# A change to a kernel

A Trainium2 kernel in raw Bass. Each change is traced through the code before it is run; then its result is given, and at the end why.

## The inputs

From the reference program:

~~~python
D_MODEL = 1024
BATCH = 1
SEQ = 2048
DEPTH = 1
DEC_BATCH = 8
DEC_SEQ = 1
PAST_LEN = 4096
PAGE_SIZE = 128
N_META = 16
D_MIX = D_MODEL
D_ATT = D_MIX // 2
D_RNN = D_MIX - D_ATT
HEAD_DIM = 64
N_ATT_HEADS = D_ATT // HEAD_DIM
N_RNN_BLOCKS = 8
RNN_BLOCK = D_RNN // N_RNN_BLOCKS
RNN_CONV = 4
RG_C = 8.0
D_FF = 11 * D_MODEL // 4
FFN_CONV = 3
Q_BLOCK = 128
EPS = 1e-6
ATT_SCALE = HEAD_DIM ** -0.5
FORGET_BIAS_LO = 2.0
FORGET_BIAS_HI = 6.0
D_IN = 3 * D_ATT + N_ATT_HEADS + 2 * D_RNN
SPLIT_IDX = (D_ATT, 2 * D_ATT, 3 * D_ATT, 3 * D_ATT + N_ATT_HEADS, 3 * D_ATT + N_ATT_HEADS + D_RNN)
kernel_name = 'fox_rglru_hymba_decode_step'
~~~

The reference program's inputs, by name, type and shape:

~~~text
x_prompt: float32 [1, 2048, 1024]
x_sample: float32 [8, 1, 1024]
cache_k: float32 [1, 320, 128, 8, 64]
cache_v: float32 [1, 320, 128, 8, 64]
cache_logf: float32 [1, 320, 128, 8]
state_rnn_h: float32 [1, 8, 512]
state_rnn_conv: float32 [1, 8, 3, 512]
state_ffn_conv: float32 [1, 8, 2, 2816]
page_table: int32 [8, 32]
meta_tokens: float32 [16, 1024]
norm_mix: float32 [1, 1024]
w_in: float32 [1, 1024, 2568]
b_forget: float32 [1, 8]
rnn_conv_w: float32 [1, 4, 512]
rnn_conv_b: float32 [1, 512]
w_rg_a: float32 [1, 8, 64, 64]
b_rg_a: float32 [1, 512]
w_rg_x: float32 [1, 8, 64, 64]
b_rg_x: float32 [1, 512]
rg_lambda: float32 [1, 512]
norm_att_out: float32 [1, 512]
norm_rnn_out: float32 [1, 512]
w_out: float32 [1, 1024, 1024]
norm_ffn: float32 [1, 1024]
w_ffn_up: float32 [1, 1024, 5632]
ffn_conv_w: float32 [1, 3, 2816]
ffn_conv_b: float32 [1, 2816]
w_ffn_down: float32 [1, 2816, 1024]
norm_final: float32 [1024]
~~~

## The kernel

This version passes the check below. Parts that the changes do not touch are left out, as marked.

~~~python
from contextlib import ExitStack
import numpy as np
import concourse.bass as bass
from concourse import mybir
F32 = mybir.dt.float32
F32R = mybir.dt.float32r
BF16 = mybir.dt.bfloat16
I32 = mybir.dt.int32
ALU = mybir.AluOpType
ACT = mybir.ActivationFunctionType
AX = mybir.AxisListType
P = 128
DM = 1024
KC = DM // P
DATT = 512
DRNN = 512
NH = 8
# ... lines 18 to 24 left out
NMETA = 16
# ... lines 26 to 29 left out
SEQ = 2048
TPR = NMETA + SEQ
NS = 8
TP = 2080
NB = 5
BW = TP // NB
NT = 17
TAIL = TP - (NT - 1) * P
# ... lines 38 to 161 left out
def build(nc, a, out):
    ctx = ExitStack()
    with ctx:
# ... lines 165 to 222 left out
        FD = sb("FD", [P, NT, 2 * NH], F32, m1f)
# ... lines 224 to 263 left out
        earlier = Vpg[:, 0].rearrange("p b n -> p (b n)")
# ... lines 265 to 304 left out
        gfin = sb("gfin", [P, DM], F32, m4)
        yr = sb("yr", [P, 4], F32, m4)
        yq = sb("yq", [P, 4, KC], F32, m4)
# ... lines 308 to 313 left out
        YT = sb("YT", [P, 4, DM], F32, m4)
# ... lines 315 to 323 left out
        PS = ctx.enter_context(nc.psum_tensor("PS", [P, 8, 512], F32))
# ... lines 325 to 366 left out
        go = sem("go")
# ... lines 368 to 448 left out
        y_tp = sem("y_tp")
        y_tk = sem("y_tk")
        y_sq = sem("y_sq")
        y_rc = sem("y_rc")
        y_nm = sem("y_nm")
        y_st = sem("y_st")
        block = ctx.enter_context(nc.Block())
        @block.sync
        def _(e):
# ... lines 458 to 460 left out
            e.dma_start(xin[0:NMETA, 0], a["meta_tokens"]).then_inc(x_first, 16)
            e.dma_start(xin[NMETA:P, 0], a["x_prompt"][0][0:P - NMETA, :]).then_inc(x_ld[0], 16)
            for t in range(1, NXI):
                e.dma_start(xin[:, t], a["x_prompt"][0][t * P - NMETA:(t + 1) * P - NMETA, :]).then_inc(x_ld[t], 16)
# ... lines 465 to 472 left out
            e.dma_start(xin[0:NMETA, 0], a["x_prompt"][0][SEQ - NMETA:SEQ, :]).then_inc(x_ld[0], 16)
            e.dma_start(xin[NMETA:NMETA + NS, 0], a["x_sample"][:, 0, :]).then_inc(x_last, 16)
# ... lines 475 to 488 left out
            def fetch_values(h, v):
                e.dma_start(VA[:, v, 0:16, 0:HD], vrows[0:SEQ, bass.ds(h * HD, HD)].rearrange("(t p) d -> p t d", p=P))\
                    .then_inc(va_ld[v], 16)
                e.dma_start(VA[0:NMETA, v, 16, 0:HD], vrows[SEQ:TPR, bass.ds(h * HD, HD)]).then_inc(va_ld[v], 16)
# ... lines 493 to 509 left out
            def fetch_keys(s, g):
                e.wait_ge(kpp, 16 * s + g - 3)
                e.sem_inc(go, 1)
                fetch_pages("cache_k", Kpg, kg_ld, s, g)
            def fetch_cached_values(s, g):
                e.wait_ge(vd, 16 * s + g + 1)
                e.sem_inc(go, 1)
                fetch_pages("cache_v", Vpg, vg_ld, s, g)
            def sync_head(i, u, order, more):
                for what, n in order:
# ... lines 520 to 523 left out
                    if what == "values" and more:
                        e.wait_ge(pv, 51 * i + 1)
                        e.sem_inc(go, 1)
                        fetch_values(i + 1, 1 - u)
                    if what == "head" and more > 1:
                        e.wait_ge(prep, 7 * i + 14)
                        e.sem_inc(go, 1)
                        e.wait_ge(dec, i + 3)
                        e.sem_inc(go, 1)
                        fetch_head(i + 2)
                    if what == "query" and more > 1:
                        e.wait_ge(kf, 4 * i + 5)
                        e.sem_inc(go, 1)
# ... lines 537 to 595 left out
            def fetch_v(m, u):
                src = a["w_out"][m] if m < 8 else a["w_up"][(m - 8) // 2, m % 2]
                e.dma_start(VR[:, u], src).then_inc(v_ld[u], 16)
            def fetch_norm(n):
                src = mixT.rearrange("(k p) n -> p k n", p=P)
                if n == 9:
                    e.dma_start(MF[:, 0:4, 9 * HB:TPR], src[:, 0:4, 9 * HB:TPR]).then_inc(mix_ld[n], 16)
                    e.dma_start(MF[:, 4:8, 9 * HB:TP], src[:, 4:8, 9 * HB:TP]).then_inc(mix_ld[n], 16)
                else:
                    e.dma_start(MF[:, :, cols(n, HB)], src[:, :, cols(n, HB)]).then_inc(mix_ld[n], 16)
            def fetch_x2_rows(n, half):
                b, s = n - 10, n % NRS
                src = x2T.rearrange("(k p) n -> p k n", p=P)
# ... lines 609 to 614 left out
                e.dma_start(NR[:, s, 4 * half:4 * half + 4], src[:, 4 * half:4 * half + 4, cols(b, HB)])\
# ... lines 616 to 665 left out
            def fetch_down(n, oc, h):
                if not (isinstance(n, int) and n < 2):
                    e.wait_ge(d_lo, n - 1)
                e.dma_start(DR[:, h], a["w_down"][oc, h]).then_inc(dr_ld[h], 16)
# ... lines 670 to 678 left out
            def fetch_x2(n, oc, j, v):
                if not (isinstance(n, int) and n < 2):
                    e.wait_ge(y_tp, n)
                e.dma_start(YX[:, v], x2T[bass.ds(oc * P, P), cols(j)]).then_inc(yx_ld[v], 16)
# ... lines 683 to 691 left out
            for j in range(NB):
                def sync_pair(i, last=False, fills=((), (), (), ())):
                    n, oc = 16 * j + 4 * i, 2 * i
                    ahead = not (last and j == NB - 1)
                    for c in range(4):
                        if c < 2:
                            fetch_down(n + c + 2, oc + 1, c)
                        elif ahead:
                            fetch_down(n + c + 2, 0 if last else oc + 2, c - 2)
                        if c == 1:
                            fetch_x2(8 * j + oc + 1, oc + 1, j, 1)
                        if c == 3 and ahead:
                            fetch_x2(8 * j + oc + 2, 0 if last else oc + 2, j + 1 if last else j, 0)
# ... lines 705 to 707 left out
                if j == 0:
# ... lines 709 to 715 left out
                    fetch_x2(1, 1, 0, 1)
                    e.dma_start(gfin[:], a["norm_final"][0].partition_broadcast(P)).then_inc(nf_ld, 16)
                    fetch_down(4, 2, 0)
                    fetch_down(5, 2, 1)
                    fetch_x2(2, 2, 0, 0)
                    sync_pair(1)
                else:
                    with e.Fori(0, 2) as i:
# ... lines 724 to 729 stand in the diff
            pool.inc(e.memset(identF[:], 0.0))
            pool.inc(e.memset(epsT[:], EPS))
            pool.settle()
            pool.inc(e.affine_select(out=identF[:], in_=identF[:], compare_op=ALU.not_equal, fill=1.0, base=0,
                                     pattern=[[-1, P]], channel_multiplier=1))
            for m in (identB, maskQ, maskK, onesF, triu, rh0, attS):
                pool.inc(e.memset(m[:], 1.0 if m in (onesF, triu) else 0.0))
            pool.settle()
# ... lines 738 to 745 left out
            def split_w(n, use, u):
# ... lines 747 to 749 left out
                e.sem_inc(go, 1)
# ... lines 751 to 757 left out
            for q in range(4):
                d = slice(q * PAGES, (q + 1) * PAGES)
                pool.inc(e.tensor_tensor(prior[d, d], triu[d, d], identF[d, d], ALU.subtract))
            e.wait_ge(x_tp, NT - NXI)
            e.memset(xin[0:TAIL, 0], 0.0).then_inc(x_pad, 1)
# ... lines 763 to 785 left out
            def prepare(i, v, first=0, last=7):
                own = 7 * i
                K = K0 if i == 0 else Kst2[:]
                if first == 0:
                    e.wait_ge(st_ld, 80 * i + 64)
                for n in range(first, last):
                    e.wait_ge(prep, own + n)
                    e.sem_inc(go, 1)
# ... lines 794 to 808 left out
            def pool_products(s, v, first, last):
                for g in range(first, last):
# ... lines 811 to 817 left out
                    e.sem_inc(go, 1)
                    e.tensor_tensor(prod[:, g % 4], Kpg[:, g % 4], qb[:, v].unsqueeze(1).to_broadcast([P, 2, DATT]),
# ... lines 820 to 876 left out
            e.wait_ge(kpp, 16 * NS)
# ... lines 878 to 880 left out
            def gain_v(m, u):
# ... lines 882 to 884 left out
                e.sem_inc(go, 1)
                gain = gains[:, 0:KC] if isinstance(m, int) and m < 8 else gains[:, KC:2 * KC]
                e.tensor_tensor(VR[:, u], VR[:, u], gain.unsqueeze(2).to_broadcast([P, KC, P]), ALU.mult)                    .then_inc(v_gn, 1)
            def halve_v(m, u):
# ... lines 889 to 893 left out
                e.sem_inc(go, 1)
# ... lines 895 to 909 left out
            def square(k, j, s, first):
# ... lines 911 to 913 left out
                else:
# ... lines 915 to 917 left out
                    e.tensor_tensor(R2[:, cols(j)], R2[:, cols(j)], sqt[:], ALU.add).then_inc(x2_acc, 1)
# ... lines 919 to 964 left out
        def _(e):
# ... lines 966 to 968 left out
            ):
                e.dma_start(dst, src).then_inc(c_ld, 16)
            act0 = Steps(e, a0)
            def mean_square(t, rows=P):
# ... lines 973 to 978 left out
                e.activation(st0[0:rows, s, 1:2], st0[0:rows, s, 0:1], ACT.Sqrt, bias=epsT[0:rows],
                             scale=1.0 / DM).then_inc(x_sq, 1)
            def empty(t, rows=P):
# ... lines 982 to 986 left out
                e.activation(XH[:, :, t * P:t * P + rows], nrm[:, :, 0:rows], ACT.Copy).then_inc(x_ev, 1)
                e.activation(xst[:, u, :, 0:rows], raw[:, :, 0:rows], ACT.Copy).then_inc(x_ev, 1)
# ... lines 989 to 1002 left out
            e.dma_start(rh0[:, :, 0:NS], a["rnn_h"]).then_inc(c_ld, 16)
# ... lines 1004 to 1006 left out
            def take_tail(ev, slot, stored):
                e.wait_ge(t_pe, ev + 2)
                e.wait_ge(t_st[slot], stored + 1)
                e.activation(TS[0:TAIL, slot, 0], PS[0:TAIL, 5, 0:P], ACT.Copy).then_inc(t_ev, 1)
                e.wait_ge(t_ev, ev + 2)
            lp = out["logf_prompt"][0, 0]
            def store_pair(c, forget=False):
                for j in range(NB):
                    store_block(2 * c + 1, j, xrT[bass.ds(c * P, P), :], z_st)
                    if forget and j == 0:
                        e.wait_ge(l_ax, 1)
                        e.activation(FE[:], FE[:], ACT.Exp, scale=-1.0).then_inc(l_ex, 1)
                    if forget and j == 2:
                        e.wait_ge(f_dv, 2)
                        e.dma_start(lp[0:SEQ, :].rearrange("(t p) h -> p t h", p=P), FL[:, 0:16]).then_inc(f_st, 16)
                        e.dma_start(lp[SEQ:TPR, :], FL[0:NMETA, 16]).then_inc(f_st, 16)
                        e.dma_start(out["logf_sample"][0, :, 0, :], FL[NMETA:NMETA + NS, 16]).then_inc(f_st, 16)
                take_tail(c, 0, 32 * c)
                e.dma_start(out["rnn_conv_prompt"][0, 0][:, bass.ds(c * P, P)],
                            TS[NMETA - 3:NMETA, 0, 0]).then_inc(t_st[0], 16)
                e.dma_start(out["rnn_conv_sample"][0][:, 2, bass.ds(c * P, P)],
                            TS[NMETA:NMETA + NS, 0, 0]).then_inc(t_st[0], 16)
                if forget:
# ... lines 1030 to 1032 left out
                    e.activation(sp[:, :, 2], sp[:, :, 1], ACT.Exp, scale=-1.0).then_inc(l_ex, 1)
# ... lines 1034 to 1044 left out
            def take_rows(ev, slot, stored, j, kv, c):
# ... lines 1046 to 1048 left out
                e.activation(TS[0:TAIL, slot, 3], PS[0:TAIL, 5, 3 * P:4 * P], ACT.Copy).then_inc(t_ev, 1)
# ... lines 1050 to 1056 left out
                if j == NB - 1:
                    e.dma_start(one_k[kv][:, f], TS[NMETA:NMETA + NS, slot, 3]).then_inc(t_st[slot], 16)
            def take_states(ev, slot, stored, c):
                e.wait_ge(t_pe, ev + 2)
                e.wait_ge(t_st[slot], stored + 1)
                e.activation(TS[0:TP - TPR + 1, slot, 0], PS[0:TP - TPR + 1, 5, 0:P], ACT.Copy).then_inc(t_ev, 1)
# ... lines 1063 to 1065 left out
                e.dma_start(out["rnn_h_sample"][0][:, f], TS[1:1 + NS, slot, 0]).then_inc(t_st[slot], 16)
            for i in range(2):
# ... lines 1068 to 1073 left out
                for u in range(2):
# ... lines 1075 to 1091 left out
                    e.dma_start(qrow[:, bass.ds(c * P, P)], TS[NMETA:NMETA + NS, slot, 0]).then_inc(t_st[slot], 16)
                    for j in range(NB):
# ... lines 1094 to 1097 left out
                        e.sem_inc(go, 1)
# ... lines 1099 to 1105 left out
                        e.sem_inc(go, 1)
                        e.activation(RW[:, cols(j)], RT[:, 1], ACT.Tanh, bias=sp[:, bass.ds(c, 1), 0],
                                     scale=sp[:, bass.ds(c, 1), 0]).then_inc(r_act, 1)
                        e.activation(RA[:, cols(j)], RT[:, 1], ACT.Exp, bias=sp[:, bass.ds(c, 1), 6],
                                     scale=sp[:, bass.ds(c, 1), 6]).then_inc(r_act, 1)
# ... lines 1111 to 1114 left out
                    e.activation(RW[:], RW[:], ACT.Sqrt, scale=0.25).then_inc(r_act, 1)
# ... lines 1116 to 1126 left out
            e.activation(KA[0:HD, 0], K0[0:HD], ACT.Copy).then_inc(prep, 1)
# ... lines 1128 to 1137 left out
            for g in range(2):
                for b in range(2):
                    e.wait_ge(lf_tp, 8 * g + b + 1)
                    e.activation(xtp[:, 512 * b:512 * b + 512], PS[:, b, :], ACT.Copy).then_inc(lf_ev, 1)
                for b in range(2):
                    e.wait_ge(lf_tp, 8 * g + b + 3)
                    e.activation(earlier[:, 512 * b:512 * b + 512], PS[:, 4 + b, :], ACT.Copy).then_inc(lf_ev, 1)
                for b in range(2):
                    e.wait_ge(lf_tp, 8 * g + b + 5)
                    e.activation(earlT[:, 512 * b:512 * b + 512], PS[:, 6 + b, :], ACT.Copy).then_inc(lf_ev, 1)
                for b in range(2):
                    e.wait_ge(lf_tp, 8 * g + b + 7)
                    e.activation(cwith[:, 4 * b:4 * b + 4, 4 * g:4 * g + 4],
                                 PS[:, 4 + b, :].rearrange("p (h s g) -> p h s g", h=4, g=PAGES), ACT.Copy).then_inc(lf_ev, 1)
            def sample_exp(s, v):
                e.wait_ge(kf, 4 * s + 5)
                e.sem_inc(go, 1)
# ... lines 1155 to 1194 left out
            def act_head(i, u, plan):
                for t, (j, kt, q0, n, kr) in enumerate(TILES):
# ... lines 1197 to 1199 left out
                    e.activation(PT[0:kr, t % 3, 0:n], PS[0:kr, (u + t) % 2, 0:n], ACT.Exp, scale=0.125).then_inc(ex, 1)
                    for what, n in plan[t - 1] if t else ():
# ... lines 1202 to 1208 left out
                        if what == "evict last":
# ... lines 1210 to 1228 left out
            e.wait_ge(de, NS)
# ... lines 1230 to 1236 left out
            def norm_root(n):
# ... lines 1238 to 1240 left out
                e.activation(NG[:, n % 2], PS[:, 5, 0:QW], ACT.Sqrt, bias=epsT[:], scale=2 / DM).then_inc(nrs, 1)
            def norm_high(n):
                c = cols(n, HB)
                e.wait_ge(nst, n + 1)
                e.activation(MH[:, :, c], MF[:, :, c], ACT.Copy).then_inc(nhi, 1)
            def x2_root(j):
                e.wait_ge(nmm, 10 + j + 1)
                e.activation(R2[:, cols(j)], PS[:, 5 + j % 2, 0:BW], ACT.Sqrt, bias=epsT[:], scale=1 / DM)\
                    .then_inc(nrs, 1)
            def x2_high(n):
                e.wait_ge(nr_ld[n % NRS], rows_landed(n))
                e.wait_ge(u_mm, 35 + (n - 10) // 2 + 1)
                e.activation(MH[:, :, cols(n - 10, HB)], NR[:, n % NRS], ACT.Copy).then_inc(nhi, 1)
# ... lines 1254 to 1285 left out
            def act_up(i, u):
# ... lines 1287 to 1290 left out
                for j in range(NB):
# ... lines 1292 to 1294 left out
                    if j == 1:
                        e.wait_ge(tt_pe, f + 2)
                        e.wait_ge(tt_st[u], 32 * i + 1)
                        e.activation(TT[:, u], PS[0:TAIL, 7, 0:P], ACT.Copy).then_inc(tt_ev, 1)
                        e.wait_ge(tt_ev, f + 2)
                        e.dma_start(out["ffn_conv_prompt"][0, 0][:, bass.ds(f * P, P)], TT[NMETA - 2:NMETA, u])\
                            .then_inc(tt_st[u], 16)
                        e.dma_start(out["ffn_conv_sample"][0][:, 1, bass.ds(f * P, P)], TT[NMETA:NMETA + NS, u])\
# ... lines 1303 to 1311 left out
            rows_of = [(m * P, w) for m, w in ((0, P), (1, P), (2, P), (3, TAIL))]
            def split_down(n, h):
# ... lines 1314 to 1316 left out
                e.activation(DH[h][:], DR[:, h], ACT.Copy).then_inc(d_hi, 1)
            def inner_high(j, q):
                f = FH * j + q
                e.wait_ge(gr_ld[f % NGR], inner_landed(f))
                if f >= RING:
                    e.wait_ge(dk, 176 * (j - 1) + (FH * 14 + 2 * (q - 5) + 2 if q >= 5 else 0))
                e.activation(GH[:, f % RING], GR[f % NGR], ACT.Copy).then_inc(gg_hi, 1)
            def take_sum(n, oc, v):
# ... lines 1325 to 1332 stand in the diff
                for m in range(3):
                    e.activation(ysq[:, m], src[:, m], ACT.Square, accum_out=yq[:, m, one])
                e.activation(ysq[0:TAIL, 3], src[0:TAIL, 3], ACT.Square, accum_out=yq[0:TAIL, 3, one]).then_inc(y_tk, 1)
            def final_root(j):
                e.wait_ge(y_rc, 3 * j + 1)
                e.activation(yr[:, 0:3], yr[:, 0:3], ACT.Sqrt, bias=epsT[:], scale=1.0 / DM)
                e.activation(yr[0:TAIL, 3:4], yr[0:TAIL, 3:4], ACT.Sqrt, bias=epsT[0:TAIL], scale=1.0 / DM)\
                    .then_inc(y_sq, 1)
            def final_store(j):
                yp = out["y_prompt"][0]
                for m, (o, w) in enumerate(rows_of):
                    e.wait_ge(y_nm, 4 * j + m + 2)
                    t = j * BW + o - NMETA
                    lo = max(0, -t)
                    hi = min(w, SEQ - t)
                    e.dma_start(yp[t + lo:t + hi, :], YT[lo:hi, m]).then_inc(y_st, 16)
                    if hi < w:
                        e.dma_start(out["y_sample"][:, 0, :], YT[hi:hi + NS, m]).then_inc(y_st, 16)
# ... lines 1351 to 1358 left out
            for j in range(NB):
                def act_pair(i, first=False, last=False, fills=((), (), (), ())):
                    n, oc = 16 * j + 4 * i, 8 * j + 2 * i
                    for c in range(4):
                        if not (j == NB - 1 and last and c == 3) and not (j == 0 and first and c < 2):
                            split_down(n + c + 1, (c + 1) % 2)
                        if c == 1 and not (first and j == 0):
                            take_sum(oc - 1, 7 if first else 2 * i - 1, 1)
                            if first:
                                final_root(j - 1)
# ... lines 1369 to 1375 stand in the diff
                            for q in fills[c]:
                                inner_high(j + 1, q)
                act_pair(0, first=True)
                act_pair(1)
                act_pair(2, fills=FILLS[0])
# ... lines 1381 to 1387 stand in the diff
            for s in tt_st:
                e.wait_ge(s, 16 * FC + 1)
            e.wait_ge(f_st, 96)
        @block.vector
        def _(e):
            e.wait_ge(c_ld, 16 * 5)
            def normalise(t, rows=P):
                s = t % NXI
# ... lines 1396 to 1398 left out
                e.reciprocal(st0[0:rows, s, 2:3], st0[0:rows, s, 1:2]).then_inc(d0, 1)
# ... lines 1400 to 1402 left out
            def low(t, rows=P):
# ... lines 1404 to 1406 left out
                c = slice(t * P, t * P + rows)
# ... lines 1408 to 1411 left out
            for t in range(NT):
                if t + 2 < NT:
                    normalise(t + 2, P if t + 2 < NT - 1 else TAIL)
                low(t, P if t < NT - 1 else TAIL)
            g_steps = Steps(e, dv)
            def half_log1p(z, t, p):
                g_steps.inc(e.tensor_scalar(t, z, 2.0, None, ALU.add))
                g_steps.settle()
                g_steps.inc(e.reciprocal(t, t))
# ... lines 1421 to 1426 left out
                for k in (15, 13, 11, 9, 7, 5, 3):
                    g_steps.settle()
                    g_steps.inc(e.scalar_tensor_tensor(out=p, in0=p, scalar=1.0 / k, in1=t, op0=ALU.add, op1=ALU.mult))
                g_steps.settle()
                g_steps.inc(e.scalar_tensor_tensor(out=p, in0=p, scalar=1.0, in1=z, op0=ALU.add, op1=ALU.mult))
# ... lines 1432 to 1438 left out
            hi, lo = FD[:, :, 0:NH], FD[:, :, NH:2 * NH]
            def log_forget():
# ... lines 1441 to 1443 left out
                e.scalar_tensor_tensor(out=FE[:], in0=FW[:], scalar=-2.0, in1=logit, op0=ALU.mult, op1=ALU.add)\
# ... lines 1445 to 1449 left out
                e.scalar_tensor_tensor(out=FL[:], in0=FL[:], scalar=-2.0, in1=FW[:], op0=ALU.mult, op1=ALU.add)\
                    .then_inc(f_dv, 1)
            def decay_sums():
# ... lines 1453 to 1456 left out
                for h in range(NH):
                    g_steps.inc(e.tensor_tensor_scan(FE[:, 1:NT, h], onesF[:, 0:NT - 1], FT[:, 0:NT - 1, h], 0.0,
                                                     ALU.mult, ALU.add))
                g_steps.settle()
                g_steps.inc(e.tensor_tensor(FE[:], FE[:], within, ALU.add))
                g_steps.settle()
                g_steps.inc(e.tensor_scalar(hi.bitcast(F32R), FE[:], -8.0, None, ALU.mult))
                g_steps.settle()
                e.scalar_tensor_tensor(out=lo.bitcast(F32R), in0=FE[:], scalar=-8.0, in1=hi, op0=ALU.mult,
# ... lines 1466 to 1487 left out
            g_steps.inc(e.tensor_reduce(fsel[:], identF[:].rearrange("p (c n) -> p n c", c=4)[:, 0:NH], AX.X, ALU.add))
# ... lines 1489 to 1492 left out
            for j in range(NB):
                e.wait_ge(g_mm, j + 1)
                e.tensor_scalar(RX[:, 3 + j * BW:3 + (j + 1) * BW], PS[:, FORGET_BANKS[j], 0:BW], bf[:, 0:1], None, ALU.add)\
# ... lines 1496 to 1506 left out
            g_steps.inc(e.scalar_tensor_tensor(out=sp[:, :, 0], in0=sp[:, :, 4], scalar=4.0, in1=sp[:, :, 5],
                                               op0=ALU.mult, op1=ALU.add))
# ... lines 1509 to 1516 left out
            for i in range(2):
                for u in range(2):
# ... lines 1519 to 1525 left out
                    smp = slice(TPR, TPR + NS)
                    for j in range(NB):
# ... lines 1528 to 1533 left out
                        if j == 0:
                            e.wait_ge(r_ld, 16 * c + 16)
                            e.wait_ge(r_act, 22 * c + 1)
                            g_steps.inc(e.tensor_scalar(r[:], x[:, 0:TP], tap(0), tap(4), ALU.mult, ALU.add))
                            g_steps.settle()
                        elif j < 4:
                            g_steps.inc(e.scalar_tensor_tensor(out=r[:], in0=x[:, j:j + TP], scalar=tap(j), in1=r[:],
                                                               op0=ALU.mult, op1=ALU.add))
                            g_steps.settle()
                        else:
# ... lines 1544 to 1551 left out
                            e.scalar_tensor_tensor(out=r[:, smp], in0=x[:, 3 + TPR:3 + TPR + NS], scalar=tap(3),
                                                   in1=r[:, smp], op0=ALU.mult, op1=ALU.add).then_inc(r_conv, 1)
# ... lines 1554 to 1559 left out
                    for j in range(NB):
# ... lines 1561 to 1566 left out
                        e.scalar_tensor_tensor(out=x[:, 3 + j * BW:3 + (j + 1) * BW], in0=RT[:, 0], scalar=1.0,
                                               in1=r[:, cols(j)], op0=ALU.add, op1=ALU.mult).then_inc(r_u, 1)
# ... lines 1569 to 1603 left out
            def piece_max(i, p, banks):
                qt, pc, k0, n, rows, _ = PIECES[p]
                e.wait_ge(mm_mx, 45 * i + p + 1)
                e.tensor_reduce(MP[0:rows, qt, pc:pc + 1], PS[0:rows, banks[p % len(banks)], 0:n], AX.X, ALU.max).then_inc(mx, 1)
                if p == len(PIECES) - 1:
                    e.wait_ge(mx, 45 * i + 45)
                    e.tensor_reduce(MX[:], MP[:], AX.X, ALU.max).then_inc(nm, 1)
                    e.wait_ge(nm, 2 * i + 1)
                    e.tensor_scalar(NM[:, :, HD].bitcast(F32R), MX[:], -1.0, None, ALU.mult).then_inc(nm, 1)
            def page_scores(s, v, g):
                e.wait_ge(kpp, 16 * s + g + 1)
                e.tensor_reduce(sc[:, v, 1 + 2 * g:3 + 2 * g, :], prod[:, g % 4].rearrange("p b (h d) -> p b h d", d=HD), AX.X,
                                ALU.add).then_inc(kd, 1)
            def new_bias(g):
# ... lines 1618 to 1621 left out
                e.tensor_tensor(cb[0:1, own, 0, :], cnew[0:1, own], PS[0:1, 6, 0:4 * NH].rearrange("p (h s) -> p s h", s=4),
                                ALU.add).then_inc(cb_ok, 1)
# ... lines 1624 to 1636 left out
            def scores_end(s, v):
# ... lines 1638 to 1644 left out
                e.tensor_reduce(scw[0:1, v, 0, :], knb[:, v].rearrange("p (h d) -> p h d", d=HD), AX.X, ALU.add).then_inc(kf, 1)
# ... lines 1646 to 1649 left out
                e.tensor_reduce(mloc[:, v], sc[:, v].rearrange("p g h -> p h g"), AX.X, ALU.max).then_inc(kf, 1)
            def sample_top(s, bank):
                e.wait_ge(mr, 2 * s + 2)
                e.tensor_reduce(mtop[:], PS[0:NH, bank, 0:P], AX.X, ALU.max).then_inc(kq, 1)
# ... lines 1654 to 1660 left out
            def sample_sums(s, v):
                e.wait_ge(de, s + 1)
                e.tensor_reduce(dsum[:, v], sc[:, v].rearrange("p g h -> p h g"), AX.X, ALU.add).then_inc(dn, 1)
                e.wait_ge(dn, 2 * s + 1)
                e.tensor_copy(dwide[:, v].rearrange("p (a h) -> p a h", h=NH),
                              dsum[:, v].unsqueeze(1).to_broadcast([P, P // NH, NH])).then_inc(dn, 1)
            def dve_head(i, u, plan):
                def invert(i, rows, w):
                    e.wait_ge(rd_ld, 48 * i + 16)
                    e.reciprocal(RD[0:rows, 1, 0:w], RD[0:rows, 0, 0:w]).then_inc(rd, 1)
# ... lines 1671 to 1706 left out
            def sample_invert(s):
                e.wait_ge(df, s + 2)
                e.reciprocal(dinv[:], PS[:, 7, 0:1]).then_inc(od_s, 1)
            def sample_divide(s):
# ... lines 1711 to 1714 left out
                e.sem_inc(go, 1)
                e.scalar_tensor_tensor(out=od[:], in0=PS[:, 7, :], scalar=dinv[:, 0:1], in1=headmask[:],
                                       op0=ALU.mult, op1=ALU.mult).then_inc(od_s, 1)
            def sample_keep(s):
                e.wait_ge(av, s + 1)
                e.tensor_copy(attS[:, :, bass.ds(s, 1)], PS[:, 7, 0:4].unsqueeze(2)).then_inc(at_s, 1)
# ... lines 1721 to 1725 left out
            at = slice((NB - 1) * BW, TPR)
            e.wait_ge(pv, 51 * NH + 1)
            e.reciprocal(AO[HD:HD + 1, 0, 0:LASTP], PS[HD:HD + 1, 4 + NB % 2, 0:LASTP]).then_inc(rd, 1)
# ... lines 1729 to 1733 left out
            e.wait_ge(at_s, NS + 1)
            e.wait_ge(on, 5 * NH + 5)
            e.wait_ge(kf, 4 * NS + 1)
            e.wait_ge(dn, 2 * NS)
# ... lines 1738 to 1741 left out
            def norm_invert(n):
                e.wait_ge(nrs, n + 1)
                e.reciprocal(NG[:, n % 2], NG[:, n % 2]).then_inc(nrc, 1)
            def norm_apply(n):
# ... lines 1746 to 1748 left out
                e.tensor_tensor(x, x, gain.unsqueeze(2).to_broadcast([P, 2, KC // 2, HB]), ALU.mult).then_inc(nst, 1)
# ... lines 1750 to 1754 left out
            def add_first_residual(k):
# ... lines 1756 to 1758 left out
                e.tensor_tensor(XS[:, s], XS[:, s], PS[:, s, 0:BW], ALU.add).then_inc(u_ev, 1)
            def add_residual(m, j):
                e.wait_ge(u_mm, 5 * m + j + 1)
                e.wait_ge(xs_ld[j], 16 * m + 16)
                e.tensor_tensor(XS[:, j], XS[:, j], PS[:, j, 0:BW], ALU.add).then_inc(u_ev, 1)
# ... lines 1764 to 1767 left out
            def x2_invert(j):
                e.wait_ge(nrs, 10 + j + 1)
                e.reciprocal(R2[:, cols(j)], R2[:, cols(j)]).then_inc(nrc, 1)
# ... lines 1771 to 1801 left out
            with e.Fori(0, FC // 2) as i:
                g_steps.start(i, 2 * (2 * NB + 3 + NB))
                for u in range(2):
# ... lines 1805 to 1810 left out
                    def convolve(j):
# ... lines 1812 to 1817 left out
                        g_steps.inc(e.tensor_scalar(d, x[:, o:o + BW], tap(0), tap(3), ALU.mult, ALU.add))
                        g_steps.settle()
                        g_steps.inc(e.scalar_tensor_tensor(out=d, in0=x[:, o + 1:o + 1 + BW], scalar=tap(1), in1=d,
                                                           op0=ALU.mult, op1=ALU.add))
                        g_steps.settle()
                        ins = e.scalar_tensor_tensor(out=d, in0=x[:, o + 2:o + 2 + BW], scalar=tap(2), in1=d,
                                                     op0=ALU.mult, op1=ALU.add)
                        if j == NB - 1:
                            g_steps.inc(ins)
                            d = d[:, LASTP:LASTP + NS]
                            g_steps.settle()
                            g_steps.inc(e.tensor_scalar(d, state(0), tap(0), tap(3), ALU.mult, ALU.add))
                            g_steps.settle()
                            g_steps.inc(e.scalar_tensor_tensor(out=d, in0=state(1), scalar=tap(1), in1=d,
                                                               op0=ALU.mult, op1=ALU.add))
                            g_steps.settle()
                            ins = e.scalar_tensor_tensor(out=d, in0=x[:, 2 + TPR:2 + TPR + NS], scalar=tap(2), in1=d,
                                                         op0=ALU.mult, op1=ALU.add)
# ... lines 1836 to 1860 left out
            e.wait_ge(gcv, 5 * FC + 1)
            rows_of = [(m * P, w) for m, w in ((0, P), (1, P), (2, P), (3, TAIL))]
            def inner_low(j, q):
                f = FH * j + q
                e.wait_ge(gg_hi, f + 1)
                e.tensor_tensor(GL[:, f % RING], GR[f % NGR], GH[:, f % RING].bitcast(F32), ALU.subtract)\
                    .then_inc(gg_lo, 1)
            def add_x2(n, v):
# ... lines 1869 to 1874 stand in the diff
                e.wait_ge(y_sq, j + 1)
                e.reciprocal(yr[:, 0:3], yr[:, 0:3]).then_inc(y_rc, 1)
                e.reciprocal(yr[0:TAIL, 3:4], yr[0:TAIL, 3:4]).then_inc(y_rc, 1)
                e.wait_ge(y_rc, 3 * j + 3)
                e.wait_ge(nf_ld, 16)
                for m, (o, w) in enumerate(rows_of):
                    e.scalar_tensor_tensor(out=YT[0:w, m], in0=YT[0:w, m], scalar=yr[0:w, m:m + 1], in1=gfin[0:w],
                                           op0=ALU.mult, op1=ALU.mult).then_inc(y_nm, 1)
            e.memset(yq[:], 0.0).then_inc(y_nm, 1)
            for q in range(FH):
                inner_low(0, q)
            for j in range(NB):
                def dve_pair(i, first=False, fills=((), (), (), ())):
                    oc = 8 * j + 2 * i
                    for c in range(4):
                        if j < NB - 1:
# ... lines 1891 to 1906 stand in the diff
            def turn(t, rows=P):
                u = t % 2
                e.wait_ge(x_hn, t + 1)
                if t >= 2:
                    e.wait_ge(x_ev, 2 * t - 2)
                    e.wait_ge(x_lo, t - 1)
                for src, b in ((hn[0:rows, t % NHN], 4 * u + 2), (xin[0:rows, t % NXI], 4 * u)):
                    for k in range(KC):
                        mm = e.transpose(PS[:, b + k // 4, (k % 4) * P:(k % 4) * P + rows],
                                         src[:, k * P:(k + 1) * P], identF[0:rows, 0:rows])
                mm.then_inc(x_tp, 1)
            for t in range(NT):
                turn(t, P if t < NT - 1 else TAIL)
            def project(n, u, j, hi, lo, w_hi_t, w_lo_t):
                e.wait_ge(g_ev, 5 * n + j + 1)
                for k in range(KC):
                    for q, (w, x) in enumerate(((w_hi_t, hi), (w_hi_t, lo), (w_lo_t, hi))):
# ... lines 1924 to 1968 left out
            def tail(j, c):
                if j == 0:
# ... lines 1971 to 1974 left out
                    e.transpose(PS[0:TAIL, 5, 0:P], ZS[:, NB - 1, 3 * P:BW], identF[:]).then_inc(t_pe, 1)
# ... lines 1976 to 1983 left out
            for i in range(2):
                for u in range(2):
# ... lines 1986 to 1994 left out
                    def after_k(j):
                        if j == 0:
                            e.wait_ge(g_ev, 5 * n + 10)
                            e.wait_ge(t_ev, ev + 1)
                            e.transpose(PS[0:TAIL, 5, 0:P], ZS[:, NB - 1, 3 * P:BW], identF[:]).then_inc(t_pe, 1)
# ... lines 2000 to 2017 left out
                    e.sem_inc(go, 1)
# ... lines 2019 to 2040 left out
            def maxima_rows(i, g):
# ... lines 2042 to 2045 left out
                e.sem_inc(go, 1)
# ... lines 2047 to 2091 left out
            def turn_max(s, v, bank):
# ... lines 2093 to 2095 left out
                e.sem_inc(go, 1)
                e.transpose(PS[0:NH, bank, 0:P], mloc[:, v], identF[:]).then_inc(mr, 1)
            def spread_max(s, bank):
                e.wait_ge(kq, 2 * s + 2)
                e.sem_inc(go, 1)
                e.matmul(PS[:, bank, P:P + NH], onesF[0:NH, :], mdiag[:], start=True, stop=True).then_inc(mr, 1)
            def pe_head(i, u, plan):
# ... lines 2103 to 2127 left out
                def weight_sum():
                    e.wait_ge(dn, 2 * i + 2)
                    e.wait_ge(at_s, i + 1)
                    e.sem_inc(go, 1)
                    e.matmul(PS[:, 7, 0:1], dwide[:, u], onesF[:, 0:1], start=True, stop=True).then_inc(df, 1)
                def pages(g):
# ... lines 2134 to 2140 left out
                    if ends:
                        e.wait_ge(va_ld[u], 24 * (i - u) + 48)
                        e.sem_inc(go, 1)
# ... lines 2144 to 2187 left out
            e.wait_ge(df, NS + 1)
            e.wait_ge(av, NS)
# ... lines 2190 to 2260 left out
            def values_chunk(f, u):
                e.wait_ge(v_lo, 2 * f + 10)
                for j in range(NB):
                    dense(9 + 2 * f, 1, j)
                    if j == 0:
                        e.wait_ge(u_ev, 5 * (8 + 2 * f) + 10)
                        e.wait_ge(tt_ev, f + 1)
                        e.sem_inc(go, 1)
                        e.transpose(PS[0:TAIL, 7, 0:P], GP[u][:, 2 + TP - TAIL:2 + TP], identF[:]).then_inc(tt_pe, 1)
# ... lines 2270 to 2272 left out
                    f = 2 * i + u + 1
                    e.wait_ge(v_lo, 2 * f + 9)
                    for j in range(NB):
                        dense(8 + 2 * f, 0, j)
                    values_chunk(f, 1 - u)
            e.wait_ge(v_lo, 51)
            for j in range(NB):
# ... lines 2280 to 2289 stand in the diff
                mm.then_inc(y_tp, 1)
            for j in range(NB):
                def pe_pair(i, first=False):
                    n, oc = 16 * j + 4 * i, 8 * j + 2 * i
                    for c in range(4):
                        v, h = c // 2, c % 2
                        e.wait_ge(d_lo, n + c + 1)
                        if h == 0 and not (first and j == 0):
                            e.wait_ge(y_ev, oc + v - 1)
                        for k in range(FH):
                            kk = FH * h + k
                            if first and v == 0 and kk % 2 == 0:
                                e.wait_ge(gg_lo, FH * j + kk // 2 + 1)
                            r, m = (FH * j + kk // 2) % RING, kk % 2
                            e.matmul(PS[:, v, 0:full(j)], DH[h][:, k], GH[:, r, m, 0:full(j)], start=(kk == 0), stop=False)
                            e.matmul(PS[:, v, 0:full(j)], DH[h][:, k], GL[:, r, m, 0:full(j)], start=False, stop=False)
# ... lines 2306 to 2318 stand in the diff
    ("rnn_h_prompt", (1, 1, DRNN)), ("rnn_conv_prompt", (1, 1, 3, DRNN)), ("ffn_conv_prompt", (1, 1, 2, DFF)),
    ("k_sample", (1, NS, 1, NH, HD)), ("v_sample", (1, NS, 1, NH, HD)), ("logf_sample", (1, NS, 1, NH)),
    ("rnn_h_sample", (1, NS, DRNN)), ("rnn_conv_sample", (1, NS, 3, DRNN)), ("ffn_conv_sample", (1, NS, 2, DFF)),
]
def chunked(w):
    rows, columns = w.shape
    return w.reshape(rows // P, P, columns // P, P).transpose(2, 1, 0, 3)
def lay_out(x):
# ... lines 2327 to 2346 left out
    o["rnn_state"] = x["state_rnn_conv"][0].reshape(NS, 3, 4, P).transpose(3, 2, 1, 0)
    o["rnn_h"] = x["state_rnn_h"][0].reshape(NS, 4, P).transpose(2, 1, 0)
    rows = [x["ffn_conv_w"][0][j] for j in range(3)] + [x["ffn_conv_b"][0]]
    o["ffn_table"] = np.stack(rows).reshape(4, FC, P).transpose(2, 1, 0)
    o["ffn_state"] = x["state_ffn_conv"][0].reshape(NS, 2, FC, P).transpose(3, 2, 1, 0)
# ... lines 2352 to 2371 left out
~~~

## The check

Each version is built for the chip and then run in the instruction-level simulator with its race detector on. The run must end, and the outputs must be finite and agree with the reference within bounds. A version can fail by a data race, a semaphore race, a deadlock, NaN or inf, wrong values, a read of memory that it has not written, or a refusal by the build. The simulator fills memory that was never written with NaN and refuses most reads of bytes that still belong to an earlier tile.

## Change 1, to the kernel above

~~~diff
--- before.py
+++ after.py
@@ -724,6 +724,10 @@
                         sync_pair(i)
                 sync_pair(2, False, FILLS[0])
                 sync_pair(3, True, FILLS[1])
+            last = (NB - 1) * BW - NMETA
+            for m in range(2):
+                e.wait_ge(y_nm, 4 * NB + 6 + m)
+                e.dma_start(out["y_prompt"][0][last + m * P:last + m * P + P, :], YT[:, m]).then_inc(y_st, 16)
         @block.gpsimd
         def _(e):
             pool = Steps(e, c_pool)
@@ -1325,8 +1329,9 @@
                 e.wait_ge(y_tp, n + 2)
                 e.sem_inc(go, 1)
                 src = PS[:, 4 + v, :].rearrange("p (m n) -> p m n", n=P)
-                e.activation(YT[:, 0:3, bass.ds(oc * P, P)], src[:, 0:3], ACT.Copy)
-                e.activation(YT[0:TAIL, 3, bass.ds(oc * P, P)], src[0:TAIL, 3], ACT.Copy)
+                if n < 8 * (NB - 1):
+                    e.activation(YT[:, 0:3, bass.ds(oc * P, P)], src[:, 0:3], ACT.Copy)
+                    e.activation(YT[0:TAIL, 3, bass.ds(oc * P, P)], src[0:TAIL, 3], ACT.Copy)
                 one = bass.ds(oc, 1)
                 e.wait_ge(y_tk, n + 1)
                 e.sem_inc(go, 1)
@@ -1369,7 +1374,7 @@
                         if c == 2 and first and j:
                             final_store(j - 1)
                         if c == 3:
-                            if first and j:
+                            if first and 0 < j < NB - 1:
                                 e.wait_ge(y_st, 64 * j)
                             take_sum(oc, 2 * i, 0)
                         if j < NB - 1:
@@ -1381,7 +1386,16 @@
                 act_pair(3, last=True, fills=FILLS[1])
             take_sum(8 * NB - 1, 7, 1)
             final_root(NB - 1)
-            final_store(NB - 1)
+            last = (NB - 1) * BW - NMETA
+            e.wait_ge(y_rc, 3 * NB)
+            e.wait_ge(y_nm, 4 * NB + 5)
+            for m in (2, 3):
+                w = rows_of[m][1]
+                e.activation(YT[0:w, m], YT[0:w, m], ACT.Copy, scale=yr[0:w, m:m + 1]).then_inc(y_sq, 1)
+                e.wait_ge(y_sq, NB + m - 1)
+                hi = min(w, SEQ - last - m * P)
+                e.dma_start(out["y_prompt"][0][last + m * P:last + m * P + hi, :], YT[0:hi, m]).then_inc(y_st, 16)
+            e.dma_start(out["y_sample"][:, 0, :], YT[hi:hi + NS, 3]).then_inc(y_st, 16)
             e.wait_ge(y_st, 64 * NB + 16)
             for s in go_st:
                 e.wait_ge(s, 16 * NB * FC // 2 + 1)
@@ -1869,6 +1883,24 @@
                 e.wait_ge(dk, 22 * n + 22)
                 e.wait_ge(yx_ld[v], yx0 + 8 * (n - v) + 16)
                 e.tensor_tensor(YX[:, v], YX[:, v], PS[:, v, 0:BW], ALU.add).then_inc(y_ev, 1)
+            def scale_sum(n, oc, v):
+                e.wait_ge(y_tp, n + 2)
+                src = PS[:, 4 + v, :].rearrange("p (m n) -> p m n", n=P)
+                c = slice(oc * P, oc * P + P)
+                if oc == 0:
+                    e.wait_ge(y_st, 64 * (NB - 1))
+                e.tensor_tensor(YT[:, 0:3, c], src[:, 0:3], gfin[:, c].unsqueeze(1).to_broadcast([P, 3, P]), ALU.mult)
+                e.tensor_tensor(YT[0:TAIL, 3, c], src[0:TAIL, 3], gfin[0:TAIL, c], ALU.mult).then_inc(y_nm, 1)
+            def last_apply():
+                e.wait_ge(y_tk, 8 * NB + 1)
+                e.tensor_reduce(yr[:], yq[:], AX.X, ALU.add).then_inc(y_rc, 1)
+                e.wait_ge(y_sq, NB)
+                e.reciprocal(yr[:, 0:3], yr[:, 0:3]).then_inc(y_rc, 1)
+                e.reciprocal(yr[0:TAIL, 3:4], yr[0:TAIL, 3:4]).then_inc(y_rc, 1)
+                e.wait_ge(y_rc, 3 * NB)
+                e.wait_ge(y_nm, 4 * NB + 5)
+                for m in range(2):
+                    e.tensor_scalar(YT[:, m], YT[:, m], yr[:, m:m + 1], None, ALU.mult).then_inc(y_nm, 1)
             def final_apply(j):
                 e.wait_ge(y_tk, 8 * j + 9)
                 e.tensor_reduce(yr[:], yq[:], AX.X, ALU.add).then_inc(y_rc, 1)
@@ -1891,16 +1923,21 @@
                             for q in fills[c]:
                                 inner_low(j + 1, q)
                         if c == 1:
+                            if j == NB - 1 and not first:
+                                scale_sum(oc - 1, 2 * i - 1, 1)
                             add_x2(oc, 0)
                             if first and j:
                                 final_apply(j - 1)
                         if c == 3:
+                            if j == NB - 1:
+                                scale_sum(oc, 2 * i, 0)
                             add_x2(oc + 1, 1)
                 dve_pair(0, first=True)
                 dve_pair(1)
                 dve_pair(2, fills=FILLS[0])
                 dve_pair(3, fills=FILLS[1])
-            final_apply(NB - 1)
+            scale_sum(8 * NB - 1, 7, 1)
+            last_apply()
         @block.tensor
         def _(e):
             e.wait_ge(c_pool, 3)
@@ -2280,10 +2317,13 @@
                 dense(50, 0, j)
             values_chunk(21, 1)
             e.wait_ge(tt_pe, FC + 1)
-            def turn_sum(n, v):
+            def turn_sum(n, v, scaled=False):
                 e.wait_ge(y_ev, n + 1)
                 if not (isinstance(n, int) and n < 2):
                     e.wait_ge(y_tk, n)
+                if scaled:
+                    e.sem_inc(go, 1)
+                    e.wait_ge(y_nm, n - 8 * (NB - 1) + 4 * NB - 4)
                 e.sem_inc(go, 1)
                 for m, (o, w) in enumerate(seg(0)):
                     mm = e.transpose(PS[0:w, 4 + v, m * P:(m + 1) * P], YX[:, v, o:o + w], identF[:])
@@ -2306,13 +2346,13 @@
                             e.matmul(PS[:, v, 0:full(j)], DL[h][:, k], GH[:, r, m, 0:full(j)], start=False, stop=(kk == FC - 1))\
                                 .then_inc(dk, 1)
                         if c == 0 and not (first and j == 0):
-                            turn_sum(oc - 1, 1)
+                            turn_sum(oc - 1, 1, j == NB - 1 and not first)
                         if c == 2:
-                            turn_sum(oc, 0)
+                            turn_sum(oc, 0, j == NB - 1 and not first)
                 pe_pair(0, True)
                 with e.Fori(1, 4) as i:
                     pe_pair(i)
-            turn_sum(8 * NB - 1, 1)
+            turn_sum(8 * NB - 1, 1, True)
 _OUTS = [
     ("y_prompt", (1, SEQ, DM)), ("y_sample", (NS, 1, DM)),
     ("k_prompt", (1, 1, TPR, NH, HD)), ("v_prompt", (1, 1, TPR, NH, HD)), ("logf_prompt", (1, 1, TPR, NH)),
~~~

### Trace

1. Hunks in order.
- Sync tail: stores of `YT[:, m]`, m = 0, 1, behind `y_nm >= 26 + m`, each adding 16 to `y_st`.
- `take_sum` on ScalarE: the copies PSUM to `YT` are dropped for n >= 32. The Square reads of `PS[:, 4 + v]` stay.
- `act_pair`: the `y_st >= 64 * j` wait is dropped for j = 4.
- ScalarE tail: `final_store(4)` is replaced by scaling `YT[0:w, m]` for m = 2, 3 with `yr`, two `y_sq` increments and three stores.
- VectorE: new `scale_sum` (reads `PS[:, 4 + v]` and `gfin`, writes `YT`, waits `y_tp` and `y_st`, increments `y_nm`) and new `last_apply`.
- `dve_pair`: `scale_sum` calls for j = 4; `final_apply(4)` is replaced by `scale_sum(39, 7, 1)` and `last_apply()`.
- TensorE `turn_sum`: optional wait `y_nm >= n - 16`, used for j = 4 outside the first pair and for n = 39.

2. Count of `y_nm`. The memset gives 1, and `final_apply(j)` gives 4 each.
- `final_store(j)` waits `4j + m + 2`, so j = 0, m = 0 waits for 2, which is memset plus one apply. The base is 0.
- `final_apply(0..3)` brings it to 17; `final_apply(3)` runs at j = 4, first pair, c = 1.
- The `scale_sum` calls are n = 32 (i = 0, c = 3), 33 and 34 (i = 1), 35 and 36, 37 and 38, then 39. They bring the count to 18..25, value n - 14 after chunk n.
- `4 * NB + 5` = 25 is all eight. `last_apply` gives 26 and 27, matching the Sync waits `4 * NB + 6 + m`.
- All increments come from VectorE, so each value has one meaning.

3. Does TensorE overwrite a bank that VectorE still reads? `turn_sum(n)` writes bank `4 + n % 2`, last used by chunk n - 2. `scale_sum(n - 2)` completes at (n - 2) - 14 = n - 16, exactly the new wait.
- For n = 34 the wait is 18, which is `scale_sum(32)`. For n = 39 it is 23, which is `scale_sum(37)`.
- For n = 33 (i = 1, c = 0) it is 17, already a harmless value.
- n = 31 and 32 are unscaled, and their predecessors 29 and 30 have no VectorE reader.
- The increment sits on the second `tensor_tensor`, the last read of the bank. This write-after-read is closed by the `y_nm` wait.

4. Read after the transposes. `take_sum` waits `y_tp >= n + 2` and `scale_sum` waits the same `y_tp >= n + 2`. The offset implies a base of 1 from lines left out. Both readers are ordered after `mm.then_inc(y_tp, 1)` of chunk n.

5. Are the two readers of bank `4 + v` ordered against each other? Take n = 32, v = 0, bank 4.
- ScalarE: `wait_ge(y_tp, 34)`, `wait_ge(y_tk, 33)`, then `activation(ysq[:, m], src[:, m], ACT.Square, ...)` for m = 0..2 on all 128 partitions, then m = 3, incrementing `y_tk` to 34.
- VectorE: `wait_ge(y_tp, 34)`, `wait_ge(y_st, 256)`, then `tensor_tensor(YT[:, 0:3, c], src[:, 0:3], ...)` on all 128 partitions of bank 4.
- `scale_sum` has no wait on `y_tk`. `take_sum` has no wait on `y_nm`.
- Indirect order towards VectorE: its earlier waits include `dk >= 22n + 22` in `add_x2(32)`, and `y_sq >= 4` (from `final_root(3)` at c = 1, before `take_sum(32)`) and `y_tk >= 33` in `final_apply(3)`. The value 33 is `take_sum(31)`, one short of chunk 32. `y_st >= 256` covers the stores of `final_store(3)`, issued at c = 2, before `take_sum(32)` at c = 3.
- Indirect order towards ScalarE: `final_store(3)` waits `y_nm` up to 17, below the 18 of `scale_sum(32)`. The waits of `split_down` are left out; it stands before `take_sum` and feeds the weight ring.
- Middle trip n = 35, bank 5: both engines are released by the single increment taking `y_tp` to 37. VectorE's previous `add_x2(35)` precedes that transpose, so it cannot imply `y_tk >= 37`.
- Last trip n = 39: `take_sum(39, 7, 1)` and `scale_sum(39, 7, 1)` both wait only `y_tp >= 41` (ScalarE also `y_tk >= 40`, its own earlier work). `y_tk >= 41` is waited only afterwards, in `last_apply`.
- The Trainium skill, "PSUM — Partial Sum Buffer", states that two different engines on one bank and quadrant at once raise a collision error, a ScalarE read against a VectorE read included, and that colliding readers mostly get wrong data.
- Finding: ScalarE and VectorE read the same bank and quadrants unordered, for each of chunks 32..39. This is a PSUM bank conflict.

6. `YT` writes by `scale_sum`.
- Against the block 3 stores: `y_st >= 64 * 4` = 256 is sixteen stores, all of blocks 0..3 (no sample store, since `hi < w` arises only at j = 4). The wait at `oc == 0` closes it, which is why ScalarE may drop its own copy of that wait.
- `take_sum(31, 7, 1)` still copies (31 < 32) and precedes `final_apply(3)` through `y_tk >= 33`.
- Against the `final_apply(3)` writes: the stores waited for those `y_nm` values, so `y_st >= 256` implies them.
- `gfin` is covered by `nf_ld >= 16` in the earlier `final_apply`. One PSUM tensor input plus one SBUF input, fp32, is legal for VectorE.

7. Tail counts.
- `y_rc` is 12 after four applies. The reduce makes 13, matching `final_root(4)` waiting `3 * 4 + 1`. The reciprocals make 14 and 15 = `3 * NB`.
- `y_sq` is 5 after `final_root(4)`, matching `wait_ge(y_sq, NB)`. The scalings make 6 and 7, matching `NB + m - 1` for m = 2, 3. All come from ScalarE.
- ScalarE touches `YT[:, 2:4]`, VectorE `YT[:, 0:2]`; both only read `yr` by then, behind `y_rc >= 15` and `y_nm >= 25`.
- `y_st` at the end is 256 + 2·16 + 3·16 = 336 = `64 * NB + 16`, the full total, so the mix of Sync and ScalarE stores is unambiguous.

8. Rows. `last` = 4·416 − 16 = 1648. Blocks m = 0, 1, 2 cover 1648..2031. For m = 3, `hi` = min(32, 2048 − 1648 − 384) = 16, rows 2032..2047, and the samples are `YT[16:24, 3]`. The product sum × `gfin` × `yr` equals the old one up to rounding.

9. Deadlock? `scale_sum(32)` at c = 3 needs `turn_sum(32)`, which needs `add_x2(32)` from c = 1, already issued, and `final_store(3)`, which needs `final_apply(3)`, also earlier. `scale_sum(33)` needs `turn_sum(33)`, needing `add_x2(33)` and `y_nm >= 17`, both earlier on VectorE. `turn_sum(34)` needs 18, given before `add_x2(33)`. No cycle forms.

10. Legality. `n < 8 * (NB - 1)` needs an integer n; `act_pair` is called with literal i. The `y_nm` wait inside `Fori` is a register expression, preceded by `sem_inc(go, 1)`. On `ACT.Copy` with a per-partition `scale` the Trainium skill, "ScalarE: Activation LUTs", says the scale may be a pointer operand; whether the builder restricts this for Copy is not shown.

11. Weighing. Counts, indices and the write-after-read on banks 4 and 5 close. The one fault in the printed lines is step 5: the Square reads on ScalarE and the new `tensor_tensor` reads on VectorE share bank `4 + v` with no semaphore between them, on every schedule, first at chunk 32. The forecast is a failure by PSUM bank conflict. A pass would need the check to tolerate two unordered readers of one bank.

Verdict before the run: it fails with a data race (chance of passing: 25 in 100).

### Result

The version failed with a data race.

~~~text
PsumBankConflict: PSUM bank conflict (core 0): DVE READ(PS) and the earlier Activation READ(PS) both use PSUM bank 4, partitions 0-31, and nothing orders them: the earlier instruction is Activation instruction #1754 and engine DVE is only synchronized with Activation instructions through #1744.
Prior Instruction I-13893 : ACT Activation out=[dt.float32@ysq_set+384:[[512, 32], [1, 128]], dt.float32@yq_set+24:[[32, 32], [1, 1]]] in=[dt.float32@PS_set+2432:[[4096, 32], [1, 128]], 0, 1, 0] func=ActivationFunctionType.Square  update:S[y_tk]++1
Current Instruction I-17044 : DVE TensorTensor wait:S[y_st]>=256 out=[dt.float32@YT_set:[[4096, 128], [1024, 3], [1, 128]]] in=[dt.float32@PS_set+2048:[[4096, 128], [1, 384]], dt.float32@gfin_set:[[1024, 128], [0, 3], [1, 128]]] op=AluOpType.mult 
~~~

## Trying a fix

Step 5 found it: Activation #1754 is the m = 3 Square of `take_sum(32)`, and the DVE TensorTensor is `scale_sum(32)`'s first read, both in bank 4. `scale_sum` must wait for `take_sum(n)`'s `y_tk`, which makes n + 2; one line covers all eight chunks.

~~~diff
--- before.py
+++ after.py
@@ -1885,4 +1885,5 @@
                 e.tensor_tensor(YX[:, v], YX[:, v], PS[:, v, 0:BW], ALU.add).then_inc(y_ev, 1)
             def scale_sum(n, oc, v):
+                e.wait_ge(y_tk, n + 2)
                 e.wait_ge(y_tp, n + 2)
                 src = PS[:, 4 + v, :].rearrange("p (m n) -> p m n", n=P)
~~~

Each `scale_sum(n)` now starts after the last Square of chunk n, 34 for n = 32 through 41 for n = 39. `take_sum(n)` needs `turn_sum(n)`, fed by `add_x2(n)` and older `y_nm` counts, all issued earlier on VectorE, so no printed cycle forms. The left-out waits of `split_down` likely need only weights and finished matmuls. The remaining risk is a later fault in the tail, such as `ACT.Copy` with a pointer scale. Chance of passing: 85 in 100.

The patched version passed the check.

The run confirms that `y_tk >= n + 2` orders the two readers on each of the eight chunks, and that tail counts, stores and rows hold in the simulator; the patched version was not run on a chip. This cures the fault. It gives up the overlap of the Square reads with the scaling of the same chunk. The `y_tp` wait kept below is now implied. The remark on `split_down` guessed at left-out waits.

## Why change 1 failed

The Trainium skill, "PSUM — Partial Sum Buffer", allows no two engines on one bank and quadrant at once, read against read included. Before the change, ScalarE alone evacuated bank `4 + v`: the copies and the Squares ran on one engine, and `y_tk` held back the next transpose. On a chip, overlapping reads would raise the collision error and mostly return wrong data (not run).

The trace in hindsight. The trace's verdict was right, and step 5 decided it. The runs settle two doubts: the check does not tolerate two unordered readers of one bank (step 11), and `ACT.Copy` with a per-partition `scale` is accepted and gives values within bounds in the patched version (step 10).

Step 4 inferred from the offset a base of 1 for `y_tp`, which left-out lines would have to give, and step 5 left open the waits of `split_down`; the message shows that nothing there orders the pair it reports. The pass of the patched version agrees with the write-after-read count of step 3, the tail counts of step 7 and the absence of a cycle in step 9.

To carry over. When a change moves part of a PSUM evacuation to a second engine, check that semaphores order the two engines' accesses to one bank and quadrant, in either direction, with the later one held until the earlier one has completed. A shared wait on the producing transpose releases both engines onto the same bank and quadrant together, and read against read collides too.
